# A change to a kernel

A Trainium2 kernel in Tile. Each change is traced through the code before it is run; then its result is given, and at the end why.

## The inputs

From the reference program:

~~~python
D_MODEL = 2048
BATCH = 1
SEQ = 256
DEPTH = 1
CHUNK = 64
CONV_WIDTH = 1024
CONV_K = 3
HG_HEADS = 8
HG_DK = 128
HG_DV = 128
HG_WIDTH = HG_HEADS * HG_DK
HG_CHUNK = 16
ATT_HEADS = 8
ATT_DH = 128
ATT_WIDTH = ATT_HEADS * ATT_DH
ATT_LEFT_CHUNKS = 8
BAND = ATT_LEFT_CHUNKS + 1
MAX_REL_DIST = 256
D_FF = 4 * D_MODEL
PLE_DIM = 256
N_BRANCH = 3
EPS = 1e-6
LB_FLOOR = 1e-30
MASK_VALUE = -1e30
IN_COLS = 3 * CONV_WIDTH + 4 * HG_WIDTH + 3 * ATT_WIDTH + N_BRANCH * D_MODEL
kernel_name = "hybrid_gated_conv_hgrn2_chunkattn_encoder"
_drawn_inputs = setup_inputs
def setup_inputs(seed: int = 0) -> dict:
    key = jax.random.key(seed)
    ks = jax.random.split(key, 20)
    f32 = jnp.float32
    def nrm(k, shape, scale):
        return jax.random.normal(k, shape, f32) * scale
    return {
        "x": nrm(ks[0], (BATCH, SEQ, D_MODEL), 1.0),
        "p": nrm(ks[1], (DEPTH, BATCH, SEQ, PLE_DIM), 1.0),
        "w_in": nrm(ks[2], (DEPTH, D_MODEL, IN_COLS), D_MODEL ** -0.5),
        "conv_w": nrm(ks[3], (DEPTH, CONV_K, CONV_WIDTH), CONV_K ** -0.5),
        "hg_lb_logits": nrm(ks[4], (DEPTH, HG_WIDTH), 0.5),
        "hg_norm_g": 1.0 + nrm(ks[5], (DEPTH, HG_DV), 0.02),
        "att_rel_bias": nrm(ks[6], (DEPTH, ATT_HEADS, 2 * MAX_REL_DIST + 1), 0.2),
        "w_branch": nrm(ks[7], (DEPTH, N_BRANCH, CONV_WIDTH, D_MODEL), CONV_WIDTH ** -0.5),
        "w_o": nrm(ks[8], (DEPTH, D_MODEL, D_MODEL), D_MODEL ** -0.5),
        "w_ff1": nrm(ks[9], (DEPTH, D_MODEL, D_FF), D_MODEL ** -0.5),
        "w_ff2": nrm(ks[10], (DEPTH, D_FF, D_MODEL), D_FF ** -0.5),
        "w_ple_in": nrm(ks[11], (DEPTH, PLE_DIM, D_MODEL), PLE_DIM ** -0.5),
        "w_ple_gate": nrm(ks[12], (DEPTH, D_MODEL, D_MODEL), D_MODEL ** -0.5),
        "g_mix": 1.0 + nrm(ks[13], (DEPTH, D_MODEL), 0.02),
        "g_ff": 1.0 + nrm(ks[14], (DEPTH, D_MODEL), 0.02),
        "g_ple": 1.0 + nrm(ks[15], (DEPTH, D_MODEL), 0.02),
        "g_final": 1.0 + nrm(ks[16], (D_MODEL,), 0.02),
    }
def setup_inputs(seed=0):
    import zlib
    import numpy as np
    out = dict(_drawn_inputs(seed))
    spreads = {}
    factors = {'hg_norm_g': 8.0, 'att_rel_bias': 4.234, 'g_ff': 3.489, 'g_ple': 8.0, 'g_final': 2.904}
    for name, (base, spread) in spreads.items():
        noise = np.random.default_rng([zlib.crc32(name.encode()), seed]).standard_normal(out[name].shape)
        drawn = base * np.exp(spread * noise) if base else spread * noise
        out[name] = __import__('jax').numpy.asarray(drawn.astype(out[name].dtype))
    for name, factor in factors.items():
        out[name] = (out[name] * factor).astype(out[name].dtype)
    return out
~~~

## The kernel

This version passes the check below. Parts that the changes do not touch are left out, as marked.

~~~python
from contextlib import ExitStack
import concourse.bass as bass
import concourse.tile as tile
from concourse import mybir
from concourse._compat import with_exitstack
F32 = mybir.dt.float32
F32R = mybir.dt.float32r
U32 = mybir.dt.uint32
AF = mybir.ActivationFunctionType
ALU = mybir.AluOpType
AX = mybir.AxisListType
P = 128
T = 256
D = 2048
NK = D // P
CW = 1024
DFF = 8192
PLE = 256
EPS = 1e-6
LB_FLOOR = 1e-30
MASK = -1e30
MAX_REL = 256
GH = 4
NFG = 4
FT = DFF // P // NFG
# ... lines 26 to 32 stand in the diff
    def tile_a(name, row, col, n):
        return [("a", name, row + 1024 * j, col) for j in range(n)]
# ... lines 35 to 42 stand in the diff
        for h in range(4 * g, 4 * g + 4):
            for c in (C_HQ, C_HF, C_HG):
                out += tile_a("w_in", 0, c + P * h, 2)
        for h in range(4 * g, 4 * g + 4):
            for c in (C_AQ, C_AK):
                out += tile_a("w_in", 0, c + P * h, 2)
        out += tile_b("w_in", C_AV + 512 * g)
# ... lines 50 to 79 stand in the diff
    wp = ctx.enter_context(tc.tile_pool(name="wp", bufs=5))
    big = ctx.enter_context(tc.tile_pool(name="big", bufs=1))
    ev = ctx.enter_context(tc.tile_pool(name="ev", bufs=3))
    acc = ctx.enter_context(tc.tile_pool(name="acc", bufs=4, space=bass.MemoryType.PSUM))
# ... lines 84 to 90 stand in the diff
    for _ in range(WARM):
        PE.matmul(wz[:, 0:P], zeros, zeros, start=True, stop=True)
# ... lines 93 to 105 stand in the diff
                if r == 0:
                    for k in range(4):
                        a, b = divmod(k, 2)
                        w = slice(512 * b, 512 * b + 512)
                        nc.sync.dma_start(self.raw[:, a, w], wst[0, :, 512 * k:512 * k + 512])
                        if k == 0:
                            nc.sync.dma_start(gn, gains)
                        load_x(k, 1)
                elif r < 4:
                    for j in range(2):
                        load_x(4 * r + 2 * j, 2)
                        nc.sync.dma_start(self.raw[:, j, :], wst[r, :, 1024 * j:1024 * j + 1024])
                else:
                    nc.sync.dma_start(self.raw, wst[r].rearrange("p (a b) -> p a b", a=2))
            self.n += 1
# ... lines 121 to 127 stand in the diff
                if r < 4:
                    k = 4 * r + 2 * half + j
                    split(XN[:, k, :], xr[:, k, :], g_mix[:, k:k + 1])
                S.activation(hi[:, w], raw[:, w], AF.Copy)
                tt(lo[:, w], raw[:, w], hi[:, w].bitcast(F32), ALU.subtract)
            return hi, lo
    XN = big.tile([P, NK, 512], F32R, name="XN", tag="b32")
    def load_x(k, n):
        nc.sync.dma_start(xr[:, k:k + n, :], xT[:, k:k + n, :])
    def split(dst, src, gain=None):
        if gain is None:
            S.activation(dst[:, 0:T], src, AF.Copy)
            tt(dst[:, T:2 * T], src, dst[:, 0:T].bitcast(F32), ALU.subtract)
        else:
# ... lines 142 to 147 stand in the diff
        hi, lo = unit
        for j in range(nk):
            w = slice(w0 + P * j, w0 + P * j + P)
            k = k0 + j
            PE.matmul(ps, hi[:, w], x[:, k, :], start=first and j == 0, stop=False,
                      skip_group_check=True)
            PE.matmul(ps[:, 0:T], lo[:, w], x[:, k, 0:T], start=False, stop=last and j == nk - 1,
                      skip_group_check=True)
    def joined(ps):
        t = ev.tile([P, T], F32, name="t")
        S.activation(t, ps[:, T:2 * T], AF.Copy)
        s = ev.tile([P, T], F32, name="s")
        tt(s, ps[:, 0:T], t, ALU.add)
        return s
    def prod_a(x, n=2):
        ps = acc.tile([P, 512], F32, name="ps")
        for j in range(n):
            mm_a(ps, nxt(), x, 8 * j, first=j == 0, last=j == n - 1)
            if j < n - 1:
                step()
        return joined(ps)
    def prods(x, n, mid=None):
        p0 = acc.tile([P, 512], F32, name="ps")
        p1 = acc.tile([P, 512], F32, name="ps")
        for j in range(2):
            mm_a(p0, nxt(), x, 8 * j, first=j == 0, last=j == 1)
            mm_a(p1, nxt(), x, 8 * j, first=j == 0, last=j == 1)
        if mid:
            mid()
        yield 0, joined(p0)
        yield 1, joined(p1)
        for i in range(2, n):
            yield i, prod_a(x)
    side = []
    def step():
# ... lines 183 to 208 stand in the diff
    masks = {H: cst.tile([P, 3, 32 // H], F32, name=f"mask{H}") for H in (2, 8, 32)}
    epst = cst.tile([P, 1], F32, name="epst")
    G.memset(ones_d, 1.0 / D)
    G.memset(epst, EPS)
    G.memset(ident, 1.0)
    G.affine_select(out=ident, in_=ident, compare_op=ALU.is_equal, fill=0.0, base=0,
                    pattern=[[-1, P]], channel_multiplier=1)
    def block_mask(m, step, lo, n):
        count = m.shape[1]
        G.memset(m, 1.0)
        G.affine_select(out=m, in_=m, compare_op=ALU.is_ge, fill=0.0, base=-lo,
                        pattern=[[-step, count]], channel_multiplier=1)
        G.affine_select(out=m, in_=m, compare_op=ALU.is_ge, fill=0.0, base=lo + n - 1,
                        pattern=[[step, count]], channel_multiplier=-1)
    block_mask(mask1, 2, 0, 1)
    for H, m in masks.items():
        for j in range(3):
            block_mask(m[:, j, :], 4 * H, j * H, H)
    rstd = cst.tile([P, T], F32, name="rstd")
    rcol = cst.tile([P, 2], F32, name="rcol")
    def norm1():
        for _ in range(NORM_AT):
            yield
        a = p1.tile([P, 4, T], F32, name="sq4", tag="aq")
        S.activation(a, xr[:, 0:4, :], AF.Square)
        for r in range(1, 4):
            yield
            b = p1.tile([P, 4, T], F32, name="sq4", tag=("ak", "av")[r % 2])
            S.activation(b, xr[:, 4 * r:4 * r + 4, :], AF.Square)
            tt(a, a, b, ALU.add)
        tt(a[:, 0:2], a[:, 0:2], a[:, 2:4], ALU.add)
        tt(a[:, 0], a[:, 0], a[:, 1], ALU.add)
        S.activation(rstd, mean_square(a[:, 0]), AF.Sqrt, bias=epst)
        V.reciprocal(rstd, rstd)
        yield
        pc = bgp.tile([P, 512], F32, name="bg")
        for t in range(2):
            PE.matmul(pc[:, t:t + 1], rstd[:, P * t:P * t + P], ones_d[:, 0:1], start=True, stop=True)
        S.activation(rcol, pc[:, 0:2], AF.Copy, scale=float(D // P))
    def mean_square(ss):
        pr = bgp.tile([P, 512], F32, name="bg")
        PE.matmul(pr[:, 0:T], ones_d, ss, start=True, stop=True)
        return pr[:, 0:T]
    yhg = big.tile([P, 8, 512], F32R, name="yhg", tag="b16", bufs=2)
    yat = big.tile([P, 8, 512], F32R, name="yat", tag="b16", bufs=2)
    p1 = tc.alloc_tile_pool(name="p1", bufs=1, reuse_waits="tile")
    def scaled(dst):
        tt(dst, prod_a(XN), rstd, ALU.mult)
        step()
    cw = cst.tile([P, 3, 8], F32, name="cw")
    lbl = cst.tile([P, 8], F32, name="lbl")
    ng = cst.tile([P, 1], F32, name="ng")
    lb = cst.tile([P, 8], F32, name="lb")
    le = cst.tile([P, 8], F32, name="le")
    lr = cst.tile([P, 8], F32, name="lr")
    lbf = cst.tile([P, 8], F32, name="lbf")
    oml = cst.tile([P, 8], F32, name="oml")
    def small_inputs():
        nc.sync.dma_start(cw, convw)
        nc.sync.dma_start(lbl, lblog)
        nc.sync.dma_start(ng, normg)
        tt(lb, lbl, lbl, ALU.subtract)
        S.activation(le, lb, AF.Exp)
        V.reciprocal(lr, le)
        tt(le, le, lr, ALU.mult)
        tt(lb, le, le, ALU.subtract)
        V.tensor_scalar(lbf, lb, LB_FLOOR, None, op0=ALU.max)
        V.tensor_scalar(oml, lb, -1.0, 1.0, op0=ALU.mult, op1=ALU.add)
    def hgrn(g, W, q, f, k, sg, v):
        n8 = 2 * GH
        AT = p1.tile([P, n8, P], F32, name="AT")
        X = p1.tile([P, GH, P], F32, name="X")
        G.memset(AT, 0.0)
        qa, ka, fa = (a.rearrange("p h t -> p (h t)") for a in (q, k, f))
        Wt = W.rearrange("p (h t) c -> p h t c", t=2)
        def scores(t):
            pl = bgp.tile([P, GH, T], F32, name="pl", bufs=1)
            for h in range(GH):
                PE.matmul(pl[:, h, 0:192], k[:, h, P * t:P * t + P], W[:, 2 * h + t, :],
                          start=True, stop=True)
            return pl, AT[:, GH * t:GH * t + GH, :]
        q2, k2, f2 = (a.rearrange("p (n two) -> p n two", two=2) for a in (qa, ka, fa))
        tt(q.rearrange("p h (t c) -> p h t c", t=2), Wt[:, :, :, 0:P],
           f.rearrange("p h (t c) -> p h t c", t=2), ALU.mult)
        S.activation(W[:, :, P:192], q2[:, :, 1].rearrange("p (c n) -> p c n", n=64), AF.Copy)
        yield
        yield
        id_b = ident.bitcast(U32)[:, None, :].to_broadcast([P, GH, P])
        m_b = mask1.bitcast(U32)[:, None, :].to_broadcast([P, GH, 64])
        for t in range(2):
            pl, at = scores(t)
            V.copy_predicated(at, id_b, pl[:, :, 0:P])
            V.copy_predicated(at.rearrange("p h (n two) -> p h n two", two=2)[:, :, :, 1], m_b,
                              pl[:, :, P:192])
            if t == 0:
                yield
        tt(q2[:, :, 1], q2[:, :, 1], f2[:, :, 0], ALU.mult)
        tt(k2[:, :, 0], k2[:, :, 0], f2[:, :, 1], ALU.mult)
        tot = p1.tile([P, GH * T // 2], F32, name="tot2")
        tt(tot, f2[:, :, 0], f2[:, :, 1], ALU.mult)
        for H in (2, 8, 32):
# ... lines 310 to 313 left out
            def over(a, m):
                return a.to_broadcast([P, a.shape[1], m, H])
            S.activation(W6[:, :, 0:2, :], q4[:, :, 1:3, :], AF.Copy)
            S.activation(W6[:, :, 3, :], q4[:, :, 3, :], AF.Copy)
            tt(W6[:, :, 2::3, :], q4[:, :, 2:4, :], over(t4[:, :, 1:3, None], 2), ALU.mult)
            tt(W6[:, :, 4, :], W6[:, :, 5, :], t4[:, :, 1:2].to_broadcast([P, n, H]), ALU.mult)
            if H < 32:
                u = p1.tile([P, n, 2], F32, name=f"u{H}")
                nt = p1.tile([P, n], F32, name=f"tot{4 * H}")
                tt(u[:, :, 1], t4[:, :, 2], t4[:, :, 3], ALU.mult)
                tt(u[:, :, 0], t4[:, :, 1], u[:, :, 1], ALU.mult)
                tt(nt, t4[:, :, 0], u[:, :, 0], ALU.mult)
            else:
                u = p1.tile([P, n, 2], F32, name=f"u{H}")
                tt(u[:, :, 1], t4[:, :, 2], t4[:, :, 3], ALU.mult)
                tt(u[:, :, 0], t4[:, :, 1], u[:, :, 1], ALU.mult)
            yield
            yield
            mk = masks[H].bitcast(U32)
            for t in range(2):
                pl, at = scores(t)
                a4 = at.rearrange("p h (b j i) -> p h b j i", j=4, i=H)
                p6 = pl[:, :, 0:192].rearrange("p h (b j i) -> p h b j i", j=6, i=H)
                for j, (tq, sk) in enumerate(((1, 0), (2, 1), (2, 0), (3, 2), (3, 0), (3, 1))):
                    m = mk[:, sk, None, :, None].to_broadcast([P, GH, nb, H])
                    V.copy_predicated(a4[:, :, :, tq, :], m, p6[:, :, :, j, :])
                if t == 0:
                    yield
            ks = slice(0, n, 2) if H == 32 else slice(0, n)
            qs = slice(1, n, 2) if H == 32 else slice(0, n)
            tt(q4[:, qs, 1:4, :], W6[:, qs, 0:5:2, :], over(t4[:, qs, 0:1, None], 3), ALU.mult)
            tt(k4[:, ks, 2, :], k4[:, ks, 2, :],
               t4[:, ks, 3:4].to_broadcast([P, k4[:, ks].shape[1], H]), ALU.mult)
            tt(k4[:, ks, 0:2, :], k4[:, ks, 0:2, :], over(u[:, ks, :, None], 2), ALU.mult)
            if H < 32:
                tot = nt
        yield
        pl = bgp.tile([P, GH, P], F32, name="bg")
        for h in range(GH):
            PE.matmul(pl[:, h, :], k[:, h, 0:P], q[:, h, P:T], start=True, stop=True)
        S.activation(X, pl, AF.Copy)
        yield
        yield
        os = p1.tile([P, 2, GH, P], F32, name="os", tag="W")
        ms = p1.tile([P, 2, GH], F32, name="ms")
        for t in range(2):
            po = bgp.tile([P, GH, P], F32, name="bg")
            for h in range(GH):
                v0, v1 = (v[:, u, P * h:P * h + P] for u in range(2))
                if t:
                    PE.matmul(po[:, h, :], X[:, h, :], v0, start=True, stop=False)
                    PE.matmul(po[:, h, :], AT[:, GH + h, :], v1, start=False, stop=True)
                else:
                    PE.matmul(po[:, h, :], AT[:, h, :], v0, start=True, stop=True)
            for h in range(GH):
                S.activation(os[:, t, h, :], po[:, h, :], AF.Square, accum_out=ms[:, t, h:h + 1])
            S.activation(ms[:, t, :], ms[:, t, :], AF.Sqrt, scale=1.0 / P, bias=epst)
            V.reciprocal(ms[:, t, :], ms[:, t, :])
            for h in range(GH):
                S.activation(os[:, t, h, :], po[:, h, :], AF.Copy, scale=ms[:, t, h:h + 1])
            yield
        for t in range(2):
            c = slice(P * t, P * t + P)
            pt = bgp.tile([P, GH, P], F32, name="bg")
            for h in range(GH):
                PE.transpose(pt[:, h, :], os[:, t, h, :], ident)
            y = k[:, :, c]
            V.scalar_tensor_tensor(y, pt, ng, sg[:, :, c], op0=ALU.mult, op1=ALU.mult)
            hi = yhg[:, GH * g:GH * g + GH, c]
            S.activation(hi, y, AF.Copy)
            tt(yhg[:, GH * g:GH * g + GH, T + P * t:T + P * t + P], y, hi.bitcast(F32),
               ALU.subtract)
            yield
    def attention(h, q, k, sT):
        yield
        scale = P ** -0.5
        bias = p1.tile([P, T], F32, name="bias", bufs=2)
        nc.sync.dma_start(bias, relb[h])
        G.memset(bias[0:64, 192:256], MASK)
        ps = bgp.tile([P, 512], F32, name="bg")
        PE.matmul(ps[:, 0:P], q[:, 0:P], k[:, 0:P], start=True, stop=True)
        PE.matmul(ps[:, P:384], q[:, P:T], k, start=True, stop=True)
        s = p1.tile([P, 384], F32, name="s_at", bufs=2)
        V.scalar_tensor_tensor(s[:, 0:P], ps[:, 0:P], scale, bias[:, P:T], op0=ALU.mult,
                               op1=ALU.add)
        V.scalar_tensor_tensor(s[:, P:384], ps[:, P:384], scale, bias, op0=ALU.mult,
                               op1=ALU.add)
        st = p1.tile([P, 8], F32, name="st", bufs=2)
        for i, (a, b) in enumerate(((0, P), (P, 384))):
            V.tensor_reduce(st[:, i:i + 1], s[:, a:b], axis=AX.X, op=ALU.max, negate=True)
            S.activation(s[:, a:b], s[:, a:b], AF.Exp, bias=st[:, i:i + 1],
                         accum_out=st[:, 2 + i:3 + i])
        V.reciprocal(st[:, 4:6], st[:, 2:4])
        for i, (a, b) in enumerate(((0, P), (P, 384))):
            S.activation(s[:, a:b], s[:, a:b], AF.Copy, scale=st[:, 4 + i:5 + i])
        yield
        yield
        yield
        pt = bgp.tile([P, 512], F32, name="bg")
        for i in range(3):
            PE.transpose(pt[:, P * i:P * i + P], s[:, P * i:P * i + P], ident)
        S.activation(sT, pt[:, 0:384], AF.Copy)
    side.append(norm1())
    for g in range(2):
        hv = p1.tile([P, 2, 512], F32, name="hv")
        hq = p1.tile([P, GH, T], F32, name="hq")
        hw = p1.tile([P, 2 * GH, 192], F32, name="W")
        hf = p1.tile([P, GH, T], F32, name="hf")
        hk = p1.tile([P, GH, T], F32, name="hk")
        hs = p1.tile([P, GH, T], F32, name="hs")
        prod_b(XN, hv)
        if g == 0:
            small_inputs()
        for j in range(GH):
            h = GH * g + j
            tt(hw[:, 2 * j:2 * j + 2, 0:P], prod_a(XN).rearrange("p (t c) -> p t c", t=2),
               rstd.rearrange("p (t c) -> p t c", t=2), ALU.mult)
            step()
            z = ev.tile([P, T], F32, name="z")
            scaled(z)
            S.activation(hf[:, j, :], z, AF.Sigmoid)
            V.tensor_scalar(hf[:, j, :], hf[:, j, :], oml[:, h:h + 1], lbf[:, h:h + 1],
                            op0=ALU.mult, op1=ALU.add)
            S.activation(hk[:, j, :], z, AF.Sigmoid, scale=-1.0)
            V.tensor_scalar(hk[:, j, :], hk[:, j, :], oml[:, h:h + 1], None, op0=ALU.mult)
            z = ev.tile([P, T], F32, name="z")
            scaled(z)
            S.activation(hs[:, j, :], z, AF.Sigmoid)
            tt(hs[:, j, :], hs[:, j, :], z, ALU.mult)
        side.append(hgrn(g, hw, hq, hf, hk, hs, hv))
        av = p1.tile([P, 2, 512], F32, name="av")
        aq = p1.tile([P, GH, T], F32, name="aq")
        ak = p1.tile([P, GH, T], F32, name="ak")
        aw = p1.tile([P, GH, 384], F32, name="aw")
        for j in range(GH):
            scaled(aq[:, j, :])
            scaled(ak[:, j, :])
            side.append(attention(GH * g + j, aq[:, j, :], ak[:, j, :], aw[:, j, :]))
        prod_b(XN, av)
        while side:
            step()
        for j in range(GH):
            po = bgp.tile([P, 512], F32, name="bg")
            v0, v1 = (av[:, t, P * j:P * j + P] for t in range(2))
            PE.matmul(po[:, 0:T], v0, aw[:, j, 0:T], start=True, stop=False,
                      skip_group_check=True)
            PE.matmul(po[:, P:T], v1, aw[:, j, T:384], start=False, stop=True,
                      skip_group_check=True)
            split(yat[:, GH * g + j, :], po[:, 0:T])
    p1.release()
    p2 = tc.alloc_tile_pool(name="p2", bufs=1, reuse_waits="tile")
# ... lines 465 to 472 stand in the diff
        tt(u[:, 2:T + 2], u[:, 2:T + 2], cc, ALU.mult)
# ... lines 474 to 649 stand in the diff
    from concourse.bass_utils import run_bass_kernel_spmd
    a = {k: np.asarray(v) for k, v in inputs.items()}
    w = {k: a[k].reshape(-1, a[k].shape[-1]) for k in
         ("w_in", "w_branch", "w_o", "w_ff1", "w_ff2", "w_ple_in", "w_ple_gate")}
    us = units()
    assert len(us) % 2 == 0
    wst = np.empty((len(us) // 2, P, 2, 1024), np.float32)
    for n, (kind, name, *at) in enumerate(us):
        m, dst = w[name], wst[n // 2, :, n % 2, :]
# ... lines 659 to 680 stand in the diff
        "relb": np.ascontiguousarray(a["att_rel_bias"][0][
            :, MAX_REL + P + np.arange(P)[:, None] - np.arange(T)[None, :]]),
# ... lines 683 to 691 stand in the diff
~~~

## The check

Each version is built for the chip and then run in the instruction-level simulator with its race detector on. The run must end, and the outputs must be finite and agree with the reference within bounds. A version can fail by a data race, a semaphore race, a deadlock, NaN or inf, wrong values, a read of memory that it has not written, or a refusal by the build. The simulator fills memory that was never written with NaN and refuses most reads of bytes that still belong to an earlier tile. Tile gives a tile its slot at its first write; tiles of one tag take their slots in the order in which the code first writes them, while other ready work may be reordered; a deadlock over slots is found when the kernel is built.

## Change 1, to the kernel above

~~~diff
--- before.py
+++ after.py
@@ -26,7 +26,8 @@
 PLE_AT = 1
 WARM = 8
 NORM_AT = 5
-LAST = 3
+NC = D // 512
+TURN_AT = 2
 C_CB, C_CC, C_CH, C_HQ, C_HF, C_HI, C_HG, C_AQ, C_AK, C_AV = [1024 * i for i in range(10)]
 C_GA, C_GB, C_GC = 10240, 12288, 14336
 def units():
@@ -35,8 +36,8 @@
     def pair_a(name, row, c0, c1):
         return [("a", name, row, c0), ("a", name, row, c1),
                 ("a", name, row + 1024, c0), ("a", name, row + 1024, c1)]
-    def tile_b(name, col):
-        return [("b", name, 256 * j, col) for j in range(8)]
+    def tile_b(name, col, row=0, n=8):
+        return [("b", name, row + 256 * j, col) for j in range(n)]
     out = []
     for g in range(2):
         out += tile_b("w_in", C_HI + 512 * g)
@@ -50,30 +51,26 @@
     for i in range(8):
         for c in (C_CC, C_CH, C_CB):
             out += tile_a("w_in", 0, c + P * i, 2)
-    for i in range(16):
+    for c in range(NC):
         for j in range(3):
-            out += tile_a("w_in", 0, (C_GA, C_GB, C_GC)[j] + P * i, 2)
-        for j in range(3):
-            out += tile_a("w_branch", j * CW, P * i, 1)
-    out += pair_a("w_o", 0, 0, P)
-    for i in range(2, 16):
-        out += tile_a("w_o", 0, P * i, 2)
+            out += tile_b("w_in", (C_GA, C_GB, C_GC)[j] + 512 * c)
+            out += tile_b("w_branch", 512 * c, j * CW, 4)
+    for c in range(NC):
+        out += tile_b("w_o", 512 * c)
     for f in range(NFG):
         out += pair_a("w_ff1", 0, f * 2048, f * 2048 + P)
         for i in range(2, FT):
             out += tile_a("w_ff1", 0, f * 2048 + P * i, 2)
-        out += pair_a("w_ff2", f * 2048, 0, P)
-        for i in range(2, 16):
-            out += tile_a("w_ff2", f * 2048, P * i, 2)
-            if f == PLE_AT and i % 4 == 2:
-                out.append(("p", "w_ple_in", 128 * (i - 2)))
-    out += pair_a("w_ple_gate", 0, 0, P)
-    for i in range(2, 16):
-        out += tile_a("w_ple_gate", 0, P * i, 2)
+        for c in range(NC):
+            out += tile_b("w_ff2", 512 * c, f * 2048)
+            if f == PLE_AT:
+                out += tile_b("w_ple_in", 512 * c, 0, 1)
+    for c in range(NC):
+        out += tile_b("w_ple_gate", 512 * c)
     return out
 @with_exitstack
-def encoder_kernel(ctx: ExitStack, tc: tile.TileContext, xT, pT, wst, gains, convw, lblog, normg,
-                   relb, out):
+def encoder_kernel(ctx: ExitStack, tc: tile.TileContext, xT, xtok, pT, wst, gains, gfin, convw, lblog,
+                   normg, relb, out):
     nc = tc.nc
     V, S, G, PE = nc.vector, nc.scalar, nc.gpsimd, nc.tensor
     cst = ctx.enter_context(tc.tile_pool(name="cst", bufs=1))
@@ -84,7 +81,7 @@
     bgp = ctx.enter_context(tc.tile_pool(name="bgp", bufs=2, space=bass.MemoryType.PSUM))
     def tt(out_, a, b, op):
         V.tensor_tensor(out_, a, b, op=op)
-    gn = cst.tile([P, 4, NK], F32, name="gn")
+    gn = cst.tile([P, 3, NK], F32, name="gn")
     zeros = cst.tile([P, P], F32, name="zeros")
     V.memset(zeros, 0.0)
     wz = bgp.tile([P, 512], F32, name="bg")
@@ -93,13 +90,13 @@
     warm = cst.tile([P, 2], F32, name="warm")
     V.memset(warm, 1.0)
     S.activation(warm[:, 0:1], warm[:, 1:2], AF.Copy)
-    g_mix, g_ff, g_ple, g_fin = (gn[:, j, :] for j in range(4))
+    g_mix, g_ff, g_ple = (gn[:, j, :] for j in range(3))
     xr = big.tile([P, NK, T], F32, name="xr", tag="b16", bufs=2)
     class Stream:
         def __init__(self):
             self.n = 0
             self.raw = None
-        def unit(self, hi=None):
+        def unit(self, hi=None, lo=None):
             r, half = divmod(self.n, 2)
             if half == 0:
                 self.raw = wp.tile([P, 2, 1024], F32, name="raw", bufs=3)
@@ -121,7 +118,8 @@
             raw = self.raw[:, half, :]
             if hi is None:
                 hi = wp.tile([P, 1024], F32R, name="hi")
-            lo = wp.tile([P, 1024], F32R, name="lo")
+            if lo is None:
+                lo = wp.tile([P, 1024], F32R, name="lo")
             m = 2 if r < 4 else 1
             for j in range(m):
                 w = slice(1024 // m * j, 1024 // m * (j + 1))
@@ -142,6 +140,8 @@
             S.activation(dst[:, 0:T], src, AF.Copy, scale=gain)
             V.scalar_tensor_tensor(dst[:, T:2 * T], src, gain, dst[:, 0:T].bitcast(F32),
                                    op0=ALU.mult, op1=ALU.subtract)
+    def wide():
+        return ev.tile([P, 512], F32, name="wide")
     stream = Stream()
     nxt = stream.unit
     def mm_a(ps, unit, x, k0, nk=8, first=False, last=False, w0=0):
@@ -183,26 +183,42 @@
         for it in side[:]:
             if next(it, StopIteration) is StopIteration:
                 side.remove(it)
+    def mm_b(ps, unit, x, k0, t, first=False, last=False, sums=False):
+        hi, lo = unit
+        for j in range(2):
+            k = k0 + j
+            w = slice(512 * j, 512 * j + 512)
+            xh = x[:, k, P * t:P * t + P]
+            xl = x[:, k, T + P * t:T + P * t + P]
+            PE.matmul(ps, xh, hi[:, w], start=first and j == 0, stop=False)
+            PE.matmul(ps, xh, lo[:, w], start=False, stop=False)
+            PE.matmul(ps, xl, hi[:, w], start=False, stop=last and j == 1)
+    def prod_t(x, n=8):
+        ps = [acc.tile([P, 512], F32, name="ps") for _ in range(2)]
+        for u in range(n):
+            unit = nxt()
+            for t in range(2):
+                mm_b(ps[t], unit, x, 2 * u, t, first=u == 0, last=u == n - 1)
+            step()
+        return ps
     def prod_b(x, dst):
-        ps = [acc.tile([P, 512], F32, name="ps") for _ in range(2)]
-        for u in range(8):
-            hi, lo = nxt()
-            for j in range(2):
-                k = 2 * u + j
-                w = slice(512 * j, 512 * j + 512)
-                for t in range(2):
-                    xh = x[:, k, P * t:P * t + P]
-                    xl = x[:, k, T + P * t:T + P * t + P]
-                    PE.matmul(ps[t], xh, hi[:, w], start=k == 0, stop=False)
-                    PE.matmul(ps[t], xh, lo[:, w], start=False, stop=False)
-                    PE.matmul(ps[t], xl, hi[:, w], start=False, stop=k == NK - 1)
-            step()
+        ps = prod_t(x)
         def evacuate():
             yield
             yield
             for t in range(2):
                 S.activation(dst[:, t, :], ps[t], AF.Copy, scale=rcol[:, t:t + 1])
         side.append(evacuate())
+    def turn(src, c, put):
+        for _ in range(TURN_AT):
+            yield
+        for q in range(2):
+            pt = bgp.tile([P, 2, T], F32, name="bg")
+            for b in range(2):
+                for t in range(2):
+                    PE.transpose(pt[:, b, P * t:P * t + P],
+                                 src[t][:, P * (2 * q + b):P * (2 * q + b) + P], ident)
+            put(4 * c + 2 * q, pt)
     ident = cst.tile([P, P], F32, name="ident")
     ones_d = cst.tile([P, P], F32, name="ones_d")
     mask1 = cst.tile([P, 64], F32, name="mask1")
@@ -465,8 +481,8 @@
     ycv = p2.tile([P, 8, 512], F32R, name="ycv")
     for i in range(8):
         u = p2.tile([P, T + 2], F32, name="u", bufs=2)
-        y = p2.tile([P, T], F32, name="y", bufs=2)
-        cc = p2.tile([P, T], F32, name="cc", bufs=2)
+        y = p2.tile([P, 512], F32, name="m", bufs=4)[:, 0:T]
+        cc = wide()[:, 0:T]
         G.memset(u[:, 0:2], 0.0)
         scaled(cc)
         scaled(u[:, 2:T + 2])
@@ -474,176 +490,143 @@
         V.tensor_scalar(y, u[:, 2:T + 2], cw[:, 2, i:i + 1], None, op0=ALU.mult)
         V.scalar_tensor_tensor(y, u[:, 1:T + 1], cw[:, 1, i:i + 1], y, op0=ALU.mult, op1=ALU.add)
         V.scalar_tensor_tensor(y, u[:, 0:T], cw[:, 0, i:i + 1], y, op0=ALU.mult, op1=ALU.add)
-        cb = p2.tile([P, T], F32, name="cb", bufs=2)
+        cb = wide()[:, 0:T]
         scaled(cb)
         tt(y, y, cb, ALU.mult)
         split(ycv[:, i, :], y)
     M = p2.tile([P, NK, 512], F32R, name="M")
-    for i in range(NK):
-        sg = []
-        for j in range(3):
-            z = p2.tile([P, T], F32, name=f"g{j}", tag=("cc", "cb", "y")[j], bufs=2)
-            scaled(z)
-            S.activation(z, z, AF.Sigmoid)
-            sg.append(z)
+    def put_m(k, pt):
+        hi = M[:, k:k + 2, 0:T]
+        S.activation(hi, pt, AF.Copy)
+        tt(M[:, k:k + 2, T:2 * T], pt, hi.bitcast(F32), ALU.subtract)
+    hh = None
+    for c in range(NC):
+        m = [p2.tile([P, 512], F32, name="m", bufs=4) for _ in range(2)]
         for j, y in enumerate((ycv, yhg, yat)):
-            tt(sg[j], prod_a(y, 1), sg[j], ALU.mult)
-            if j:
-                tt(sg[0], sg[0], sg[j], ALU.add)
-        split(M[:, i, :], sg[0])
-    hh = big.tile([P, NK, T], F32, name="hh", tag="b16", bufs=2)
-    for r in range(2):
-        nc.sync.dma_start(hh[:, 8 * r:8 * r + 8, :], xT[:, 8 * r:8 * r + 8, :])
+            ps = prod_t(XN)
+            sg = [wide() for _ in range(2)]
+            for t in range(2):
+                S.activation(sg[t], ps[t], AF.Sigmoid, scale=rcol[:, t:t + 1])
+            ps = prod_t(y, 4)
+            for t in range(2):
+                if j == 0:
+                    tt(m[t], ps[t], sg[t], ALU.mult)
+                else:
+                    tt(sg[t], ps[t], sg[t], ALU.mult)
+                    tt(m[t], m[t], sg[t], ALU.add)
+        side.append(turn(m, c, put_m))
+    hh = big.tile([P, 2, D], F32, name="hh", tag="b16", bufs=2)
+    for t in range(2):
+        nc.sync.dma_start(hh[:, t, :], xtok[:, t, :])
     XF = big.tile([P, NK, 512], F32R, name="XF", tag="b32")
-    def add_square(ss, src, first):
-        if first:
-            S.activation(ss, src, AF.Square)
-        else:
-            q = ev.tile([P, T], F32, name="sq")
-            S.activation(q, src, AF.Square)
-            tt(ss, ss, q, ALU.add)
-    ss = cst.tile([P, T], F32, name="ss")
-    for i, s in prods(M, NK):
-        tt(hh[:, i, :], hh[:, i, :], s, ALU.add)
-        split(XF[:, i, :], hh[:, i, :], g_ff[:, i:i + 1])
-        add_square(ss, hh[:, i, :], i == 0)
+    def put_split(dst, gain):
+        def put(k, pt):
+            for b in range(2):
+                split(dst[:, k + b, :], pt[:, b, :], gain[:, k + b:k + b + 1])
+        return put
+    def chunk(c, t):
+        return hh[:, t, 512 * c:512 * c + 512]
+    def add_square(ss, c, t):
+        junk = wide()
+        S.activation(junk, chunk(c, t), AF.Square, accum_out=ss[:, t, c:c + 1])
+    def mean_rows(dst, ss, t):
+        V.tensor_reduce(dst[:, t:t + 1], ss[:, t, :], axis=AX.X, op=ALU.add)
+        V.tensor_scalar(dst[:, t:t + 1], dst[:, t:t + 1], 1.0 / D, EPS, op0=ALU.mult, op1=ALU.add)
+    ss = cst.tile([P, 2, NC], F32, name="ss")
+    for c in range(NC):
+        ps = prod_t(M)
+        for t in range(2):
+            tt(chunk(c, t), ps[t], chunk(c, t), ALU.add)
+        side.append(turn([chunk(c, t) for t in range(2)], c, put_split(XF, g_ff)))
+        for t in range(2):
+            add_square(ss, c, t)
     p2.release()
-    r2 = cst.tile([P, T], F32, name="r2")
-    def norm2():
-        V.tensor_scalar(r2, mean_square(ss), EPS, None, op0=ALU.add)
-        V.reciprocal(r2, r2)
+    r2 = cst.tile([P, 2], F32, name="r2")
+    for t in range(2):
+        mean_rows(r2, ss, t)
+    V.reciprocal(r2, r2)
+    pf = tc.alloc_tile_pool(name="pf", bufs=1, reuse_waits="tile")
+    gf = pf.tile([P, D], F32, name="gf")
     p3 = tc.alloc_tile_pool(name="p3", bufs=1, reuse_waits="tile")
     A = p3.tile([P, FT, 512], F32R, name="A")
     pr = p3.tile([P, 2, T], F32, name="pr")
     nc.sync.dma_start(pr, pT)
+    nc.sync.dma_start(gf, gfin.to_broadcast([P, D]))
     PX = p3.tile([P, 2, 512], F32R, name="PX")
     for k in range(2):
         split(PX[:, k, :], pr[:, k, :])
-    pe = big.tile([P, NK, T], F32, name="pe", tag="b16", bufs=2)
-    def embed(c):
-        un = nxt()
-        for j in range(4):
-            if j < 2:
-                ps = bgp.tile([P, 512], F32, name="bg")
-            else:
-                if j == 2:
-                    p2 = bgp.tile([P, 2, 512], F32, name="pl", bufs=1)
-                ps = p2[:, j - 2, :]
-            mm_a(ps, un, PX, 0, nk=2, first=True, last=True, w0=T * j)
-            t = ev.tile([P, T], F32, name="t")
-            S.activation(t, ps[:, T:2 * T], AF.Copy)
-            tt(pe[:, 4 * c + j, :], ps[:, 0:T], t, ALU.add)
+    pe = big.tile([P, 2, D], F32, name="pe", tag="b16", bufs=2)
+    XG = None
     for f in range(NFG):
-        for i, s in prods(XF, FT, None if f else norm2):
+        for i, s in prods(XF, FT):
             u = ev.tile([P, T], F32, name="z")
             V.scalar_tensor_tensor(u, s, 0.0, s, op0=ALU.max, op1=ALU.mult)
             split(A[:, i, :], u)
-        for i, s in prods(A, NK):
-            tt(s, s, r2, ALU.mult)
-            tt(hh[:, i, :], hh[:, i, :], s, ALU.add)
+        if f == NFG - 1:
+            XG = big.tile([P, NK, 512], F32R, name="XG", tag="b32")
+        for c in range(NC):
+            ps = prod_t(A)
+            for t in range(2):
+                V.scalar_tensor_tensor(chunk(c, t), ps[t], r2[:, t:t + 1], chunk(c, t),
+                                       op0=ALU.mult, op1=ALU.add)
             if f == NFG - 1:
-                if i == 0:
-                    XG = big.tile([P, NK, 512], F32R, name="XG", tag="b32")
-                split(XG[:, i, :], hh[:, i, :], g_ple[:, i:i + 1])
-                add_square(ss, hh[:, i, :], i == 0)
-            if f == PLE_AT and i % 4 == 2:
-                embed(i // 4)
-    def norm3():
-        S.activation(rstd, mean_square(ss), AF.Sqrt, bias=epst)
-        V.reciprocal(rstd, rstd)
-    HG = p3.tile([P, NK, T], F32, name="HG")
-    ss2 = cst.tile([P, T], F32, name="ss2")
-    def gated(i, s, h=slice(0, T)):
-        S.activation(s, s, AF.Sigmoid)
-        tt(s, s, pe[:, i, h], ALU.mult)
-        tt(hh[:, i, h], hh[:, i, h], s, ALU.add)
-    for i, s in prods(XG, NK - LAST, norm3):
-        tt(s, s, rstd, ALU.mult)
-        gated(i, s)
-        add_square(ss2, hh[:, i, :], i == 0)
-        S.activation(HG[:, i, :], hh[:, i, :], AF.Copy, scale=g_fin[:, i:i + 1])
-    his = p3.tile([P, 2 * LAST, 1024], F32R, name="his", tag="A")
-    pss = [acc.tile([P, 512], F32, name="ps") for _ in range(LAST)]
-    halves = [slice(0, P), slice(P, T)]
-    XG2 = XG.rearrange("p k (two t) -> p k two t", two=2)
-    for m in range(LAST):
-        for u in range(2):
-            hi, lo = nxt(his[:, 2 * m + u, :])
-            for j in range(8):
-                k = 8 * u + j
-                PE.matmul(pss[m][:, 0:T], lo[:, P * j:P * j + P], XG[:, k, 0:T], start=k == 0,
-                          stop=False, skip_group_check=True)
-    rms = cst.tile([P, 2], F32, name="rms")
-    rc = cst.tile([P, 2], F32, name="rc")
-    sqs = {}
-    rfs = []
-    def main_part(n, m):
-        h = halves[n]
-        dst = pss[m].rearrange("p (two t) -> p two t", two=2)[:, :, h]
-        for k in range(NK):
-            u, j = divmod(k, 8)
-            PE.matmul(dst, his[:, 2 * m + u, P * j:P * j + P], XG2[:, k, :, h], start=False,
-                      stop=k == NK - 1, skip_group_check=True)
-    def finish(n, m):
-        i, h = NK - LAST + m, halves[n]
-        t = ev.tile([P, P], F32, name="t")
-        s = ev.tile([P, P], F32, name="s")
-        S.activation(t, pss[m][:, T + P * n:T + P * n + P], AF.Copy)
-        tt(s, pss[m][:, h], t, ALU.add)
-        tt(s, s, rstd[:, h], ALU.mult)
-        gated(i, s, h)
-        q = sqs[n, m] = ev.tile([P, P], F32, name="sq")
-        if m < LAST - 1:
-            S.activation(q, hh[:, i, h], AF.Square)
-        else:
-            tt(q, hh[:, i, h], hh[:, i, h], ALU.mult)
-            S.activation(warm[:, 0:1], s[:, 0:1], AF.Sqrt, scale=0.0)
-    def sums(n, ms):
-        if 0 in ms:
-            rfs.append(bgp.tile([P, 512], F32, name="bg"))
-            PE.matmul(rfs[n][:, P:P + 1], ss2[:, halves[n]], ones_d[:, 0:1], start=True, stop=False)
-        for m in ms:
-            PE.matmul(rfs[n][:, P:P + 1], sqs[n, m], ones_d[:, 0:1], start=False,
-                      stop=m == LAST - 1)
-    def factor(n):
-        S.activation(rms[:, n:n + 1], rfs[n][:, P:P + 1], AF.Sqrt, bias=epst)
-        if n == 0:
-            S.activation(warm[:, 0:1], rms[:, 0:1], AF.Sigmoid, scale=0.0)
-        V.reciprocal(rc[:, n:n + 1], rms[:, n:n + 1])
-        dg = ev.tile([P, P], F32, name="z")
-        V.tensor_scalar(dg, ident, rc[:, n:n + 1], float(D), op0=ALU.mult, op1=ALU.mult)
-        PE.matmul(rfs[n][:, 0:P], ones_d, dg, start=True, stop=True)
-    def write(n, parts):
-        h, i = halves[n], 0
-        for c, w in parts:
-            i0 = i
-            for _ in range(c):
-                if i < NK - LAST:
-                    o = HG[:, i:i + w, h]
-                    tt(o, o, rfs[n][:, None, 0:P].to_broadcast([P, w, P]), ALU.mult)
-                else:
-                    V.scalar_tensor_tensor(HG[:, i, h], hh[:, i, h], g_fin[:, i:i + 1],
-                                           rfs[n][:, 0:P], op0=ALU.mult, op1=ALU.mult)
-                i += w
-            nc.sync.dma_start(out[:, i0:i, h], HG[:, i0:i, h])
-    for m in range(LAST):
-        main_part(0, m)
-        finish(0, m)
-    sums(0, range(LAST - 1))
-    main_part(1, 0)
-    sums(0, [LAST - 1])
-    finish(1, 0)
-    main_part(1, 1)
-    factor(0)
-    finish(1, 1)
-    for m in range(2, LAST):
-        main_part(1, m)
-        finish(1, m)
-    sums(1, range(LAST))
-    factor(1)
-    write(0, ((8, 1), (4, 1), (4, 1)))
-    write(1, ((1, 3), (1, 5), (1, 5), (3, 1)))
+                side.append(turn([chunk(c, t) for t in range(2)], c, put_split(XG, g_ple)))
+                for t in range(2):
+                    add_square(ss, c, t)
+            if f == PLE_AT:
+                ps = prod_t(PX, 1)
+                for t in range(2):
+                    S.activation(pe[:, t, 512 * c:512 * c + 512], ps[t], AF.Copy)
+    r3 = cst.tile([P, 2], F32, name="r3")
+    ss2 = cst.tile([P, 2, NC], F32, name="ss2")
+    rf = cst.tile([P, 2], F32, name="rf")
+    def inverse_rms(dst, ss, t):
+        mean_rows(dst, ss, t)
+        S.activation(dst[:, t:t + 1], dst[:, t:t + 1], AF.Sqrt)
+        V.reciprocal(dst[:, t:t + 1], dst[:, t:t + 1])
+    def gated(c, t, ps):
+        sg = wide()
+        S.activation(sg, ps, AF.Sigmoid, scale=r3[:, t:t + 1])
+        tt(sg, sg, pe[:, t, 512 * c:512 * c + 512], ALU.mult)
+        tt(chunk(c, t), chunk(c, t), sg, ALU.add)
+        add_square(ss2, c, t)
+    def write(t):
+        c = NC - 1
+        V.scalar_tensor_tensor(chunk(c, t), chunk(c, t), rf[:, t:t + 1], gf[:, 512 * c:D],
+                               op0=ALU.mult, op1=ALU.mult)
+        nc.sync.dma_start(out[:, t, 512 * c:D], chunk(c, t))
+        for i in range(c):
+            if i % 2:
+                V.tensor_scalar(chunk(i, t), chunk(i, t), rf[:, t:t + 1], None, op0=ALU.mult)
+            else:
+                S.activation(chunk(i, t), chunk(i, t), AF.Copy, scale=rf[:, t:t + 1])
+            nc.sync.dma_start(out[:, t, 512 * i:512 * i + 512], chunk(i, t))
+    for t in range(2):
+        inverse_rms(r3, ss, t)
+    for c in range(NC - 1):
+        ps = prod_t(XG)
+        for t in range(2):
+            gated(c, t, ps[t])
+            tt(chunk(c, t), chunk(c, t), gf[:, 512 * c:512 * c + 512], ALU.mult)
     p3.release()
+    p4 = tc.alloc_tile_pool(name="p4", bufs=1, reuse_waits="tile")
+    his = p4.tile([P, 6, 1024], F32R, name="his")
+    los = p4.tile([P, 6, 1024], F32R, name="los")
+    ps = [acc.tile([P, 512], F32, name="ps") for _ in range(2)]
+    us = []
+    for u in range(8):
+        us.append(nxt(his[:, u, :], los[:, u, :]) if u < 6 else nxt())
+        mm_b(ps[0], us[u], XG, 2 * u, 0, first=u == 0, last=u == 7)
+    gated(NC - 1, 0, ps[0])
+    for u in range(8):
+        mm_b(ps[1], us[u], XG, 2 * u, 1, first=u == 0, last=u == 7)
+    inverse_rms(rf, ss2, 0)
+    write(0)
+    gated(NC - 1, 1, ps[1])
+    inverse_rms(rf, ss2, 1)
+    write(1)
+    p4.release()
+    pf.release()
 def kernel(**inputs):
     import numpy as np
     import concourse.bacc as bacc
@@ -659,22 +642,23 @@
         if kind == "a":
             r, c = at
             dst.reshape(P, 8, P)[:] = m[r:r + 1024, c:c + P].reshape(8, P, P).transpose(1, 0, 2)
-        elif kind == "b":
+        else:
             r, c = at
             dst.reshape(P, 2, 512)[:] = m[r:r + 256, c:c + 512].reshape(2, P, 512).transpose(1, 0, 2)
-        else:
-            (c,) = at
-            dst.reshape(P, 4, 2, P)[:] = m[:, c:c + 512].reshape(2, P, 4, P).transpose(1, 2, 0, 3)
     def feature_major(m, n):
         return np.ascontiguousarray(m.reshape(T, n, P).transpose(2, 1, 0))
+    def token_major(m):
+        return np.ascontiguousarray(m.reshape(2, P, -1).transpose(1, 0, 2))
     def per_partition(v, n):
         return v.reshape(n, P).T
     arrays = {
         "xT": feature_major(a["x"][0], NK),
+        "xtok": token_major(a["x"][0]),
         "pT": feature_major(a["p"][0, 0], 2),
         "wst": wst.reshape(-1, P, 2048),
         "gains": np.ascontiguousarray(np.stack(
-            [per_partition(a[k].reshape(-1), NK) for k in ("g_mix", "g_ff", "g_ple", "g_final")], 1)),
+            [per_partition(a[k].reshape(-1), NK) for k in ("g_mix", "g_ff", "g_ple")], 1)),
+        "gfin": a["g_final"].reshape(1, D),
         "convw": np.ascontiguousarray(np.stack([per_partition(a["conv_w"][0, j], 8) for j in range(3)], 1)),
         "lblog": np.ascontiguousarray(per_partition(a["hg_lb_logits"][0], 8)),
         "normg": np.ascontiguousarray(a["hg_norm_g"][0].reshape(P, 1)),
@@ -683,9 +667,9 @@
     }
     nc = bacc.Bacc("TRN2", target_bir_lowering=False, num_devices=1)
     args = [nc.dram_tensor(k, v.shape, F32, kind="ExternalInput").ap() for k, v in arrays.items()]
-    out = nc.dram_tensor("out", (P, NK, T), F32, kind="ExternalOutput").ap()
+    out = nc.dram_tensor("out", (P, 2, D), F32, kind="ExternalOutput").ap()
     with tile.TileContext(nc) as tc:
         encoder_kernel(tc, *args, out)
     r = run_bass_kernel_spmd(nc, [arrays], core_ids=[0])
     o = r.results[0]["out"]
-    return np.ascontiguousarray(o.transpose(2, 1, 0)).reshape(1, T, D)
+    return np.ascontiguousarray(o.transpose(1, 0, 2)).reshape(1, T, D)
~~~

### Trace

1. The diff, hunk by hunk:
 - Constants: `LAST` goes; `NC = 4` and `TURN_AT = 2` come.
 - `units()`: gates, branches, `w_o`, `w_ff2`, `w_ple_in` and `w_ple_gate` become "b" units; `w_ff1` stays "a".
 - Arguments gain `xtok` and `gfin`; `gn` shrinks to 3 gains.
 - `unit` takes `lo` from outside; `wide()` adds an ev tag of 2 KiB with 3 buffers.
 - `mm_b`, `prod_t`, `prod_b`, `turn`: token-major products in two acc banks, then transposes through a "bg" bank, run from `side`.
 - Conv: `y` moves to tag "m", `cc` and `cb` to "wide".
 - Mixing: `M` is written by `put_m` from `turn`; `hh` becomes `[P, 2, D]`; `XF` is written by `put_split` from `turn`.
 - Feed-forward: `r2` is per token; `pe`, `XG`, `gf` and pool `pf` are added.
 - Tail: `p4` with `his` and `los`; `write` to token-major `out`.
 - Host side: packing and output layout.

2. Space, since the p1 and p2 phases are tight. In bytes: wp 24576 + 20480 + 20480 = 65536; big 32768 + 2·16384 = 65536; ev 3·(1024·3 + 2048) = 15360; cst with 32-byte padding about 3872. Base 150304. p2: 16384 + 32768 + 2·1056 + 4·2048 = 59456, total 209760. p1 from its printed tiles is 60448, total 210752. The Trainium skill gives about 208 KiB usable, that is 212992 bytes, so both fit. The p3 phase (8192 + 32768 + 2048 + 4096) and the p4 phase (8192 + 49152) are smaller. PSUM: acc 4 banks, "bg" 2, "pl" 2, eight in all.

3. Unit order against consumption. In the mixing loop `prod_t(XN)` takes 8 units and `prod_t(y, 4)` takes 4, as `tile_b(...)` and `tile_b("w_branch", 512 * c, j * CW, 4)` supply. For `w_ff2`, 8 units per chunk and then one `w_ple_in` unit when `f == PLE_AT`, matching `prod_t(PX, 1)`. The count of each family is even in total: 144, 32, 128, 128, 4, 32. No mismatch here.

4. `mm_b` flags: the group starts at `first and j == 0` and stops at `last and j == 1`, over a whole 512-column bank. One group per bank, so the zero region harms no other group. Legal shapes: stationary 128 columns, moving 512.

5. `turn` timing. `for _ in range(TURN_AT): yield` means that the first and second `next` stop at yields; the third runs both `q` passes. So a turn appended to `side` does nothing until the third `step()` after it. Every consumer must therefore read its columns after three steps.

6. Question: is `M` complete for its readers? Turn c=0..2 runs in the next chunk's first `prod_t(XN)` after u=2. Turn c=3 is appended just before `prod_t(M)` with c=0. There u=0 reads M 0,1, u=1 reads 2,3, u=2 reads 4,5, then the third `step()` writes M 12..15. Those are read at u=6 and u=7. The write precedes the read in the code, and Tile orders the pair. The "m" tag has four slots: c=0 uses two, c=1 two, and c=2 needs c=0's, already turned by then.

7. The slot of `hh`: b16 has two slots. `yhg` and `yat` are last read inside the loop, before the `hh` DMAs. `pe` comes next, at f=1, after `yat`'s end. `XF` takes b32 after `XN`'s last reads; its first write is turn c=0 inside `prod_t(M)` c=1, which falls later than all `XN` reads. No cycle.

8. Question: is `XF` complete for its readers? In the `w_o` loop, `side.append(turn([chunk(c, t) for t in range(2)], c, put_split(XF, g_ff)))` comes after each `prod_t(M)`. Turn c=0 runs in c=1's product after u=2 and writes XF 0..3; turn c=1 writes 4..7 in c=2; turn c=2 writes 8..11 in c=3. Turn c=3 is appended after the last `prod_t(M)` and would write 12..15.

9. What follows, in order: `add_square`, `p2.release()`, `mean_rows`, `V.reciprocal`, pool allocations, DMAs, `split(PX...)`. None calls `step()`. There is no `while side: step()`; the only one printed is in the attention loop. Then `for i, s in prods(XF, FT)` begins. `prods` runs `mm_a(p0, nxt(), x, 8 * j, ...)` and the same for `p1`, with j=0 reading k=0..7 and j=1 reading k=8..15. It calls `step()` nowhere; `mid` is None; `nxt` is `stream.unit`, which holds no step either, and `joined` and `split` hold none.

10. Further on: i=2 goes to `prod_a(x)`, whose `if j < n - 1: step()` gives one step after j=0. That is step one; its j=1 then reads k=8..15 again. i=3 gives step two, with the same reads. Only i=4's step, between its halves, is the third and writes XF 12..15. So the matmuls of i=0, 1, 2 and 3 read XF 12, 13, 14 and 15 ahead of their writes in the code. Tile sees a read followed by a write, and holds the write behind the read; no order of the machine can put the data there first.

11. What those bytes hold: `XF` was first written at columns 0..3, so it owns the b32 slot, the one that `XN` had. XF 12..15 has not been written for this tile; the bytes are those of `XN`, the earlier tile, and the simulator refuses such a read.

12. The remaining places. `XG`: turn c=3 is followed by `prod_t(XG)`, whose u=2 step runs it before u=6 reads k=12, as with `M`. The tail matmuls without steps come after every turn is done. `his` and `los` cover u<6; u=6 and 7 use two ordinary wp buffers, held to the end, among five. `write` reads `rf` after `inverse_rms`, and chunks 0..2 already carry `gf`. `gf` arrives by DMA and Tile waits for it. VectorE instructions take at most one tensor input from PSUM: `tt(sg[t], ps[t], sg[t])`, `tt(M.., pt, hi)`. Nothing earlier than step 10 fails.

13. Weighing: space, units, flags and slots close. The certain fault is that the last `turn` for `XF` is still pending when the first feed-forward products read columns 12..15; it occurs on every schedule. The forecast is that the build completes and the run stops at a read of XF bytes that no instruction has written for that tile, still holding `XN`'s data.

Verdict before the run: it reads memory that it has not written, or goes out of bounds (chance of passing: 4 in 100).

### Result

The version read memory that it had not written, or went out of bounds.

~~~text
RuntimeError: Attempt to read data for sbuf tensor XF_7275 (id: 1069) accessed memory that's potentially conflicting with
  - XN_89 (line 132, id: 10)
~~~

## Trying a fix

Steps 9 to 11 found it: `XF_7275` (id 1069) is read at columns 12 to 15, while the pending turn leaves `XN_89` (line 132, id 10) there. The repair must finish that turn before the code's first read of `XF` 12 to 15. The `M` and `XG` turns finish in time.

~~~diff
--- before.py
+++ after.py
@@ -541,4 +541,6 @@
         for t in range(2):
             add_square(ss, c, t)
+    while side:
+        step()
     p2.release()
     r2 = cst.tile([P, 2], F32, name="r2")
~~~

Three calls of `step()` pass both yields of the last turn and write XF 12 to 15 before the code's first read of `XF`. `side` holds only that turn, so the loop ends. It adds no tile and takes no unit; its two "bg" tiles follow the existing rotation. The `hh` chunk 3 it reads is already summed. What remains is a fault in the tail or in the numbers that this read hid. Chance of passing: 88 in 100.

The patched version passed the check.

The pass confirms that draining `side` before the first products of `XF` removes the refused read, and that the tail and the numbers hid no fault the check can see. The patched version was not run on a chip. The patch cures the order. By the code, the drain could also stand between the halves in `prods`, since the opening j=0 half reads only k=0 to 7.

## Why change 1 failed

The rule that decides the case, no read of bytes still belonging to an earlier tile, is the checker's; the order comes from the code. The earlier kernel wrote every `split(XF[:, i, :], ...)` directly inside the `w_o` loop, before any read.

A chip would be harmed too (not run): the code puts the read first, so the products of i=0 to 3 at f=0 would take XN's old values at XF 12 to 15.

The trace in hindsight. The forecast was right. One line of step 1 is false, without bearing on the forecast: `pe` and `XG` are not added, since the earlier kernel had both; the change gives `pe` the shape `[P, 2, D]` and moves the `XG = big.tile(...)` line ahead of the chunk loop. Steps 9 and 10 decided it, and both hold. Step 11's owner of the bytes is confirmed by the message; the message names no columns, and 12 to 15 come from the code. The 60448 bytes of p1 in step 2 depend on `n`, set in left-out lines. The build's success settles the space doubt, and the pass of the patched version settles for the checker the `XG` and tail doubts of step 12.

To carry over. When a direct write is moved into a delayed generator advanced by `step()`, count the steps between the last append and the first reader of its columns, including whether the next consumer steps at all before that read.
